# Four-layer trunk: convolution, feed-forward, gated recurrence and mixture of experts

A Trainium2 kernel in raw Bass, and a series of changes to it. Each change is traced through the code, then its result is given.

SP streams the weights in numbered pieces through the six-slot ring `raw`. For each piece ACT writes a high part into `w_hi`, DVE writes the remainder into `w_lo`, and PE multiplies high by high, high by low and low by high; `raw_loaded`, `hi_ready`, `lo_ready` and `piece_used` order the ring by piece count. Between layers ACT takes sums of squares and roots, DVE normalises and adds the residual into `h`, PE transposes the tokens into PSUM, and ACT and DVE split the result into `xt_hi` and `xt_lo`. The residual, norm and turn steps are counted per tile of 128 tokens by `source_ready`, `squares_ready`, `normed`, `turn_hi` and `turn_lo`. Each engine runs its own instruction stream, and the hand-overs between engines go through semaphores.

## The inputs

The reference program's inputs, by name, type and shape:

~~~text
x: float32 [1, 256, 1024]
norm_g: float32 [2, 4, 1024]
conv_w_in: float32 [1, 1024, 2048]
conv_b_in: float32 [1, 2048]
conv_dw_w: float32 [1, 31, 1024]
conv_dw_b: float32 [1, 1024]
conv_ln_g: float32 [1, 1024]
conv_ln_b: float32 [1, 1024]
conv_w_out: float32 [1, 1024, 1024]
conv_b_out: float32 [1, 1024]
hgrn_w_in: float32 [1, 1024, 4096]
hgrn_lower_bounds: float32 [2, 1024]
hgrn_norm_g: float32 [1, 128]
hgrn_w_out: float32 [1, 1024, 1024]
ffn_w_gu: float32 [1, 1024, 5632]
ffn_w_down: float32 [1, 2816, 1024]
moe_router: float32 [1, 1024, 8]
moe_w_gu: float32 [1, 8, 1024, 7168]
moe_w_down: float32 [1, 8, 3584, 1024]
~~~

## The kernel

This version passes the check below. Parts that the changes do not touch are left out, as marked.

~~~python
from contextlib import ExitStack
import concourse.bass as bass
from concourse import mybir
F32 = mybir.dt.float32
F32R = mybir.dt.float32r
I32 = mybir.dt.int32
U32 = mybir.dt.uint32
ACT = mybir.ActivationFunctionType
ALU = mybir.AluOpType
AX = mybir.AxisListType
P = 128
EPS = 1e-6
BANK = 512
PIECE = 2048
SCATTER_BANKS = (3, 4, 7, 2)
RAW_RING = 6
SPLIT_RING = 3
def trunk(nc, x, norm_g, conv_w_in, conv_b_in, conv_dw_w, conv_dw_b, conv_ln_g, conv_ln_b,
          conv_w_out, conv_b_out, hgrn_w_in, hgrn_lower_bounds, hgrn_norm_g, hgrn_w_out,
          ffn_w_gu, ffn_w_down, moe_router, moe_w_gu, moe_w_down, out):
    _, S, D = x.shape
    TT = S // P
    KT = D // P
    W = conv_dw_w.shape[1]
    FFN = ffn_w_down.shape[1]
    E = moe_router.shape[2]
    ED = moe_w_down.shape[2]
    HEADS = D // P
    HB = HEADS * TT
    FFN_CHUNK = 256
    FFN_STEPS = FFN // FFN_CHUNK
    MOE_CHUNK = 512
    MOE_STEPS = ED // MOE_CHUNK
    JOBS = 2 * E
    LEVELS = [64, 32, 16, 8, 4, 2, 1]
    assert TT == 2 and KT == 8 and FFN % FFN_CHUNK == 0 and ED % MOE_CHUNK == 0 and FFN_STEPS % 2 == 1
    CONV_IN = 0
    CONV_OUT = CONV_IN + 2 * D * KT * P // (P * PIECE)
    FFN0 = CONV_OUT + D * D // (P * PIECE)
    HGRN_QF = FFN0 + 3 * FFN_STEPS
    HGRN_VG = HGRN_QF + 2 * D * D // (P * PIECE)
    HGRN_OUT = HGRN_VG + 2 * D * D // (P * PIECE)
    MOE = HGRN_OUT + D * D // (P * PIECE)
    EXPERT_PIECES = 6 * MOE_STEPS
    EXPERT_TURNS = EXPERT_PIECES // RAW_RING
    with ExitStack() as ctx:
        def sb(name, shape, dt=F32):
            return ctx.enter_context(nc.sbuf_tensor(name, shape, dt))
        def sem(name):
            return ctx.enter_context(nc.semaphore(name))
# ... lines 51 to 95 left out
            def take(cls, n):
                cls.at += n
                assert cls.at <= 17408, cls.at
                return scratch[:, cls.at - n:cls.at]
# ... lines 100 to 138 left out
        psum = ctx.enter_context(nc.psum_tensor("psum", [P, 8, BANK], F32))
        LBD = hgrn_lower_bounds.shape[0]
        NG = 0
        B_IN = NG + 8 * KT
        DW_B = B_IN + 2 * KT
        LN_G = DW_B + KT
        LN_B = LN_G + KT
        LB = LN_B + KT
        ROWS0 = LB + LBD * KT
        TAPS = P
        HALF_W = (W + 1) // 2
        PE_CONV = (3, 5, 7)
        DVE_CONV = (0, 1, 2, 4, 6)
        def tap_col(w, k):
            a, b = divmod(w, HALF_W)
            return TAPS + a * (HALF_W * KT) + b * KT + k
        def group_bank(n):
            return 4 + 2 * (n % 2)
        def norm_no(n, t, pre):
            if n < 0:
                return t
            return TT + 2 * TT * n + (t if n == 3 else 2 * t + pre)
        raw_loaded = [sem(f"raw_loaded{i}") for i in range(RAW_RING)]
        hi_ready = sem("hi_ready")
        lo_ready = sem("lo_ready")
        piece_used = sem("piece_used")
        x_loaded = [sem(f"x_loaded{t}") for t in range(TT)]
        rows_loaded = sem("rows_loaded")
        small_loaded = sem("small_loaded")
        row_loaded = [sem(f"row_loaded{i}") for i in range(2)]
        row_used = [sem(f"row_used{i}") for i in range(2)]
        consts_ready = sem("consts_ready")
        cols_turned = sem("cols_turned")
        cols_ready = sem("cols_ready")
        lb_arg = sem("lb_arg")
        lb_exp = sem("lb_exp")
        dve_step = sem("dve_step")
        act_step = sem("act_step")
        squares_ready = sem("squares_ready")
# ... lines 178 to 248 left out
        block = ctx.enter_context(nc.Block())
        def bank(i, n=1):
            return psum[:, i:i + n, :].rearrange("p b c -> p (b c)")
        @block.sync
        def _(sp):
            def load(p, parts, turns=0):
                if p >= RAW_RING:
                    sp.wait_ge(lo_ready, turns * RAW_RING + (p - RAW_RING + 1))
                for dst, src in parts:
                    sp.dma_start(dst, src).then_inc(raw_loaded[p % RAW_RING], 32 // len(parts))
            def by_channel(p, w, k0, c0, c1=None):
                r = w.rearrange("(k p) n -> p k n", p=P)[:, k0:k0 + 4, :]
                d = raw[:, p % RAW_RING, :].rearrange("p (k n) -> p k n", k=4)
                if c1 is None:
                    return [(d, r[:, :, bass.ds(c0, 512)])]
                return [(d[:, :, 0:256], r[:, :, bass.ds(c0, 256)]), (d[:, :, 256:512], r[:, :, bass.ds(c1, 256)])]
            def by_row(p, w, r0):
                d = raw[:, p % RAW_RING, :].rearrange("p (k n) -> p k n", k=2)
                return [(d, w[bass.ds(r0, 2 * P), :].rearrange("(k p) n -> p k n", p=P))]
            for t in range(TT):
                sp.dma_start(h[:, t, :], x[0, t * P:(t + 1) * P, :]).then_inc(x_loaded[t], 16)
            first_group = [
                (0, B_IN, norm_g.rearrange("l n (k c) -> (l n k) c", c=P)),
                (B_IN, DW_B, conv_b_in.rearrange("l (k c) -> (l k) c", c=P)),
                (DW_B, LN_G, conv_dw_b.rearrange("l (k c) -> (l k) c", c=P)),
                (LN_G, LN_B, conv_ln_g.rearrange("l (k c) -> (l k) c", c=P)),
                (LN_B, LB, conv_ln_b.rearrange("l (k c) -> (l k) c", c=P)),
                (LB, ROWS0, hgrn_lower_bounds.rearrange("l (k c) -> (l k) c", c=P)),
            ]
            for a, b, src in first_group:
                sp.dma_start(prow[a:b, 0, :], src).then_inc(rows_loaded, 16)
            taps = conv_dw_w[0].rearrange("w (k c) -> (w k) c", c=P)
            sp.dma_start(prow[0:HALF_W * KT, 1, :], taps[0:HALF_W * KT, :]).then_inc(rows_loaded, 16)
            sp.dma_start(prow[0:(W - HALF_W) * KT, 2, :], taps[HALF_W * KT:W * KT, :]).then_inc(rows_loaded, 16)
            w = conv_w_in[0]
            order = [(c, kh) for c in range(4) for kh in range(2)]
            pieces = [by_channel(CONV_IN + n, w, 4 * kh, 256 * c, D + 256 * c) for n, (c, kh) in enumerate(order)]
            for p in range(CONV_OUT):
                load(p, pieces[p])
            for n in range(4):
                load(CONV_OUT + n, by_row(CONV_OUT + n, conv_w_out[0], 256 * n))
            gu, dn = ffn_w_gu[0], ffn_w_down[0]
            for kh in range(2):
                load(FFN0 + kh, by_channel(FFN0 + kh, gu, 4 * kh, 0, FFN))
            with sp.Fori(0, FFN_STEPS // 2) as i:
                for j in range(2):
# ... lines 295 to 326 left out
            with sp.Fori(0, E) as e:
                expert(e, e * EXPERT_TURNS)
            sp.wait_ge(tables_ready, 1)
            jobs = sp.value_load(jobs_n[0:1, 0:1], min_val=E, max_val=JOBS)
            with sp.If(jobs > E):
                with sp.Fori(0, E) as e:
                    expert(e, (e + E) * EXPERT_TURNS)
            for t in range(TT):
                sp.wait_ge(residual_ready, 3 * TT + t + 1)
                sp.dma_start(out[0, t * P:(t + 1) * P, :], h[:, t, :]).then_inc(out_stored, 16)
            sp.wait_ge(out_stored, TT * 16)
        @block.gpsimd
        def _(pool):
            nc.gpsimd.memset(eps[:], EPS)
            nc.gpsimd.memset(ones[:], 1.0).then_inc(consts_ready, 1)
            nc.gpsimd.iota(slot_i[:], pattern=[[1, P]], base=0, channel_multiplier=0)
            nc.gpsimd.iota(slot_p[:], pattern=[[0, 1]], base=0, channel_multiplier=1).then_inc(consts_ready, 1)
            pool.wait_ge(consts_ready, 2)
            nc.gpsimd.affine_select(out=ident[:], in_=ones[:], compare_op=ALU.is_equal, fill=0.0, base=0,
# ... lines 346 to 348 left out
            def load_row(i, src, n):
                if n:
                    pool.wait_ge(row_used[i], n)
                pool.dma_start(row[:, i, 0:src.shape[-1]], src.partition_broadcast(P)).then_inc(row_loaded[i], 16)
# ... lines 353 to 361 left out
        def _(pe):
            mm = nc.tensor.matmul
            def wait_hi(p, turns=0):
                pe.wait_ge(hi_ready, turns * RAW_RING + (p + 1))
            def wait_lo(p, turns=0):
                pe.wait_ge(lo_ready, turns * RAW_RING + (p + 1))
            def turn(n, t, src):
                pe.wait_ge(normed, TT * n + t + 1)
                for k in range(KT):
                    last = nc.tensor.transpose(psum[:, 2 * t + k // 4, (k % 4) * P:(k % 4 + 1) * P],
                                               src[:, t, k * P:(k + 1) * P], ident[:])
                    if k % 4 == 3:
                        last.then_inc(turned, 1)
            def tile_turned(n, t):
                pe.wait_ge(turn_lo, 4 * n + 2 * t + 2)
            def channel_out(p, kh, banks):
                for part, rhss in ((w_hi, (xt_hi, xt_lo)), (w_lo, (xt_hi,))):
                    (wait_hi if part is w_hi else wait_lo)(p)
                    wv = part[:, p % SPLIT_RING, :].rearrange("p (k n) -> p k n", k=4)
                    for kk in range(4):
                        for b in range(4):
                            for rhs in rhss:
                                first = kh == 0 and kk == 0 and b % 2 == 0 and part is w_hi and rhs is xt_hi
                                last = mm(psum[:, banks + b // 2, (b % 2) * S:(b % 2 + 1) * S],
                                          wv[:, kk, b * P:(b + 1) * P], rhs[:, 4 * kh + kk, :],
                                          start=first, stop=kh == 1 and kk == 3 and part is w_lo,
                                          skip_group_check=True)
                last.then_inc(piece_used, 1)
            def token_cols(p, kh, banks, tiles, turns=0, signal=piece_used):
                for part, lhss in ((w_hi, (xt_hi, xt_lo)), (w_lo, (xt_hi,))):
                    (wait_hi if part is w_hi else wait_lo)(p, turns)
                    wv = part[:, p % SPLIT_RING, :].rearrange("p (k n) -> p k n", k=4)
                    for kk in range(4):
# ... lines 395 to 399 left out
                if signal is not None:
                    last.then_inc(signal, 1)
            def token_rows(p, operands, banks, tiles, first, final, turns=0, signal=piece_used):
                for part in (w_hi, w_lo):
                    (wait_hi if part is w_hi else wait_lo)(p, turns)
                    wv = part[:, p % SPLIT_RING, :].rearrange("p (k n) -> p k n", k=2)
                    for kk in range(2):
                        for t in tiles:
                            for i, lhs in enumerate(operands(kk, t)[:2 if part is w_hi else 1]):
                                for half in range(2):
                                    last = mm(psum[:, banks + 2 * t + half, :], lhs,
                                              wv[:, kk, half * BANK:(half + 1) * BANK],
                                              start=first and kk == 0 and part is w_hi and i == 0,
                                              stop=final and kk == 1 and part is w_lo)
                if signal is not None:
                    last.then_inc(signal, 1)
            both = tuple(range(TT))
            def last_rows(p0, n0, count):
                for t in both:
                    for n in range(count):
                        done = piece_used if t else (tile_done if n == count - 1 else None)
                        token_rows(p0 + n0 + n, from_xt(2 * (n0 + n)), 4, (t,), False, n == count - 1, signal=done)
            def from_xt(k0):
                return lambda k, t: (xt_hi[:, k0 + k, t * P:(t + 1) * P], xt_lo[:, k0 + k, t * P:(t + 1) * P])
            pe.wait_ge(consts_ready, 4)
            pe.wait_ge(rows_loaded, 8 * 16)
            n = (W - HALF_W) * KT
            nc.tensor.transpose(psum[:, 4, 0:ROWS0], prow[0:ROWS0, 0, :], ident[0:ROWS0, 0:ROWS0])
            nc.tensor.transpose(psum[:, 4, P:P + HALF_W * KT], prow[0:HALF_W * KT, 1, :],
                                ident[0:HALF_W * KT, 0:HALF_W * KT])
            nc.tensor.transpose(psum[:, 4, P + HALF_W * KT:P + HALF_W * KT + n], prow[0:n, 2, :],
                                ident[0:n, 0:n]).then_inc(cols_turned, 1)
            def conv_taps(i):
                k = PE_CONV[i]
                pe.wait_ge(glu_out, k // 2 + 1)
                for w in range(W):
                    pe.wait_ge(diag_ready, W * i + w + 1)
                    mm(psum[:, 6 + i % 2, 0:S], diag[:, w, :], conv_u[:, k, w:w + S],
                       start=w == 0, stop=w == W - 1).then_inc(diag_used, 1)
            def channel_sum(k):
                if k in PE_CONV:
                    pe.wait_ge(tensor_conv_done, PE_CONV.index(k) + 1)
                else:
                    pe.wait_ge(conv_done, DVE_CONV.index(k) + 1)
                return mm(psum[:, 4, 0:S], ones[:], conv_y[:, k, :], start=k == 0, stop=k == KT - 1)
# ... lines 445 to 471 left out
            def ffn_turn(c):
                pe.wait_ge(ffn_hid, c + 1)
                for k in range(2):
                    for t in range(TT):
                        last = nc.tensor.transpose(psum[:, 2, k * S + t * P:k * S + (t + 1) * P],
                                                   hid[:, t * 256 + k * P:t * 256 + (k + 1) * P], ident[:])
                last.then_inc(ffn_turned, 1)
            def ffn_hidden(k, t):
                return ht_hi[:, k * S + t * P:k * S + (t + 1) * P], ht_lo[:, k * S + t * P:k * S + (t + 1) * P]
# ... lines 481 to 583 left out
            def moe_turn(n):
                pe.wait_ge(moe_hid, n + 2)
                for k in range(4):
                    last = nc.tensor.transpose(psum[:, 2, k * P:(k + 1) * P], hid[:, k * P:(k + 1) * P], ident[:])
                last.then_inc(moe_turned, 1)
            def slot_hidden(k0):
                return lambda k, t: (ht_hi[:, (k0 + k) * P:(k0 + k + 1) * P],
                                     ht_lo[:, (k0 + k) * P:(k0 + k + 1) * P])
# ... lines 592 to 609 left out
            def scatter(j):
                pe.wait_ge(y_ready, j + 1)
                pe.wait_ge(pick_t_ready, j + 1)
                for t in range(TT):
                    for half in range(2):
                        mm(psum[:, SCATTER_BANKS[2 * t + half], :], pick_t[:, t * P:(t + 1) * P],
                           ysb[:, half * BANK:(half + 1) * BANK], start=True, stop=True).then_inc(scattered, 1)
# ... lines 617 to 641 left out
        def _(act):
            fn = nc.scalar.activation
            warmed = [0]
            def hi(p, turns=0):
                act.wait_ge(raw_loaded[p % RAW_RING], turns * 32 + 32 * (p // RAW_RING + 1))
                if p >= SPLIT_RING:
                    act.wait_ge(piece_used, turns * RAW_RING + (p - SPLIT_RING + 1))
                fn(w_hi[:, p % SPLIT_RING, :], raw[:, p % RAW_RING, :], ACT.Copy).then_inc(hi_ready, 1)
            def load_table(func):
                fn(warm[:, warmed[0]:warmed[0] + 1], ones[:, 0:1], func)
                warmed[0] += 1
            def squares(t, src):
                fn(junk[:, t * D:(t + 1) * D], src, ACT.Square, accum_out=ssq[:, t:t + 1]).then_inc(squares_ready, 1)
            def row_root(n, t, pre):
                act.wait_ge(squares_ready, norm_no(n, t, pre) + 1)
                fn(root[:, t:t + 1], ssq[:, t:t + 1], ACT.Sqrt, scale=1.0 / D, bias=eps[:]).then_inc(root_ready, 1)
            def norm_roots(n, source):
                for t in range(TT):
                    if n == 0:
                        act.wait_ge(source_ready, t + 1)
                    elif n < 3:
                        act.wait_ge(tile_done, n + 1) if t == 0 else used((0, HGRN_QF - 1, MOE - 1)[n])
                    squares(t, source(t))
                    row_root(n, t, 0)
# ... lines 666 to 673 left out
                    if gain is None:
                        fn(xt_hi[:, 4 * kh:4 * kh + 4, tokens], bank(2 * t + kh).rearrange("p (k s) -> p k s", k=4),
                           ACT.Copy).then_inc(turn_hi, 4)
                    else:
                        for k in range(4 * kh, 4 * kh + 4):
                            fn(xt_hi[:, k, tokens], psum[:, 2 * t + kh, (k % 4) * P:(k % 4 + 1) * P], ACT.Copy,
                               scale=cols[:, gain + k:gain + k + 1]).then_inc(turn_hi, 1)
            def used(p):
                act.wait_ge(piece_used, p + 1)
            act.wait_ge(consts_ready, 4)
            load_table(ACT.Sqrt)
            for t in range(TT):
                act.wait_ge(x_loaded[t], 16)
                squares(t, h[:, t, :])
                row_root(-1, t, 1)
            hi(0)
            act.wait_ge(cols_ready, 1)
            for t in range(TT):
                turn_hi_part(0, t, NG)
            for p in range(1, 3):
                hi(p)
            load_table(ACT.Sigmoid)
            def build_diag(i, taps=range(W)):
                for w in taps:
                    if i:
                        act.wait_ge(diag_used, W * (i - 1) + w + 1)
                    col = tap_col(w, PE_CONV[i])
                    fn(diag[:, w, :], ident[:], ACT.Copy, scale=cols[:, col:col + 1]).then_inc(diag_ready, 1)
            def gate_sigmoid(c):
                used(2 * c + 1)
                if c >= 2:
                    act.wait_ge(glu_out, c - 1)
                for b in range(2):
                    k = 2 * c + b
                    fn(conv_sig[:, 2 * (c % 2) + b, :], psum[:, 2 * (c % 2) + 1, b * S:(b + 1) * S], ACT.Sigmoid,
                       bias=cols[:, B_IN + KT + k:B_IN + KT + k + 1]).then_inc(glu_sig, 1)
            def take_conv(i):
                k = PE_CONV[i]
                act.wait_ge(diag_used, W * (i + 1))
                fn(conv_y[:, k, :], psum[:, 6 + i % 2, 0:S], ACT.Identity,
                   bias=cols[:, DW_B + k:DW_B + k + 1]).then_inc(tensor_conv_done, 1)
            hi(3)
            gate_sigmoid(0)
# ... lines 717 to 736 left out
                fn(conv_sq[:, k, :], conv_y[:, k, :], ACT.Square).then_inc(conv_squared, 1)
            load_table(ACT.Sqrt)
            act.wait_ge(variance_ready, 1)
            fn(conv_t, conv_var, ACT.Sqrt).then_inc(conv_root, 1)
            load_table(ACT.Silu)
            for k in range(KT):
                act.wait_ge(conv_scaled, k + 1)
                fn(conv_sq[:, k, :], conv_y[:, k, :], ACT.Silu, scale=cols[:, LN_G + k:LN_G + k + 1],
                   bias=cols[:, LN_B + k:LN_B + k + 1]).then_inc(conv_act, 1)
                if k % 2:
                    act.wait_ge(conv_act, k + 1)
                    fn(xt_hi[:, k - 1:k + 1, :], conv_sq[:, k - 1:k + 1, :], ACT.Copy).then_inc(conv_hi, 1)
            hi(CONV_OUT + 3)
            hi(FFN0)
            load_table(ACT.Sqrt)
            norm_roots(0, lambda t: biased[:, t, :])
            turn_hi_part(1, 0, NG + 2 * KT)
            hi(FFN0 + 1)
            turn_hi_part(1, 1, NG + 2 * KT)
            act.wait_ge(lb_arg, 1)
            fn(lb_t[:, 2:4, :], lb_t[:, 0:2, :], ACT.Exp).then_inc(lb_exp, 1)
            load_table(ACT.Silu)
            def ffn_act(c, p):
                fn(act_sb.rearrange("p (t n) -> p t n", t=TT), psum[:, 0:TT, 0:FFN_CHUNK], ACT.Silu).then_inc(
                    ffn_silu, 1)
            def ffn_round(c):
                act.wait_ge(ffn_turned, c + 1)
                fn(ht_hi[:], bank(2), ACT.Copy).then_inc(ffn_ht_hi, 1)
            with act.Fori(0, FFN_STEPS // 2) as i:
                for j in range(2):
                    p = FFN0 + 2 + 3 * j
                    c = i * 2 + j
                    hi(p, i)
                    act.wait_ge(piece_used, i * RAW_RING + (p - 1))
                    act.wait_ge(piece_used, FFN0 + 2)
                    ffn_act(c, p)
                    hi(p + 1, i)
# ... lines 774 to 788 left out
            for c in range(4):
                used(HGRN_QF + 2 * c + 1)
                fn(hk[:, c * 512:(c + 1) * 512], bank(2 * (c % 2) + 1), ACT.Sigmoid).then_inc(qf_sig, 1)
                fn(hq[:, c * 512:(c + 1) * 512], bank(2 * (c % 2)), ACT.Sigmoid).then_inc(qf_sig, 1)
                for p in (HGRN_QF + 4 + 2 * c, HGRN_QF + 5 + 2 * c)[:2 * (c < 3)]:
                    hi(p)
# ... lines 795 to 800 left out
            def level(n):
                act.wait_ge(level_arg, n)
                fn(lev[n % 2], lev[n % 2], ACT.Exp).then_inc(level_exp, 1)
            level(1)
            for n in range(1, 8):
# ... lines 806 to 839 left out
            def moe_act(n, p, turns):
                act.wait_ge(piece_used, turns * RAW_RING + (p + 1))
                act.wait_ge(moe_hid, n + 1)
                fn(act_sb, bank(0), ACT.Silu).then_inc(moe_silu, 1)
            def moe_round(n):
                act.wait_ge(moe_turned, n + 1)
                fn(ht_hi[:], bank(2), ACT.Copy).then_inc(moe_ht_hi, 1)
            def gather_round(j):
                for b in range(2):
                    act.wait_ge(gathered, j * 2 + b + 1)
                    fn(xt_hi[:, 4 * b:4 * b + 4, 0:P], psum[:, 3 + b, :].rearrange("p (k s) -> p k s", k=4),
                       ACT.Copy).then_inc(xg_hi, 1)
            def take_output(j):
                act.wait_ge(piece_used, j * EXPERT_PIECES + MOE)
                fn(ysb, bank(5, 2), ACT.Copy).then_inc(y_ready, 1)
# ... lines 855 to 867 left out
                def turned_pick():
                    act.wait_ge(pick_turned, j + 1)
                    fn(pick_t, bank(7)[:, 0:TT * P], ACT.Copy).then_inc(pick_t_ready, 1)
# ... lines 871 to 887 left out
        def _(dve):
            v = nc.vector
            steps = [0]
            def step(ins):
                steps[0] += 1
                ins.then_inc(dve_step, 1)
                dve.wait_ge(dve_step, steps[0])
            def lo(p, turns=0):
                dve.wait_ge(hi_ready, turns * RAW_RING + (p + 1))
                v.tensor_tensor(w_lo[:, p % SPLIT_RING, :], raw[:, p % RAW_RING, :],
                                w_hi[:, p % SPLIT_RING, :].bitcast(F32), ALU.subtract).then_inc(lo_ready, 1)
            def inverse_root(r, va, ro, nw):
                step(v.reciprocal(ro, ro))
                step(v.tensor_tensor(nw, ro, ro, ALU.mult))
                step(v.tensor_tensor(nw, nw, va, ALU.mult))
                step(v.scalar_tensor_tensor(out=r, in0=nw, scalar=-3.0, in1=ro, op0=ALU.add, op1=ALU.mult))
            def row_factor(n, t, pre):
                one = slice(t, t + 1)
                dve.wait_ge(squares_ready, norm_no(n, t, pre) + 1)
                step(v.tensor_scalar(var[:, one], ssq[:, one], 1.0 / D, EPS, ALU.mult, ALU.add))
                dve.wait_ge(root_ready, norm_no(n, t, pre) + 1)
                inverse_root(rstd[:, one], var[:, one], root[:, one], newton[:, 0, one])
            def pre_norm(n, t):
                row_factor(n, t, 1)
                v.tensor_scalar(tok[:, t, :], h[:, t, :], rstd[:, t:t + 1], -0.5, ALU.mult, ALU.mult).then_inc(
                    normed, 1)
            def post_norm(n, t, src):
                dve.wait_ge(row_loaded[1], 16 * (n + 1))
                dve.wait_ge(squares_ready, norm_no(n, t, 0) + 1)
                v.scalar_tensor_tensor(out=tok[:, t, :], in0=src, scalar=-0.5, in1=row[:, 1, :],
                                       op0=ALU.mult, op1=ALU.mult).then_inc(gained, 1)
                row_factor(n, t, 0)
                dve.wait_ge(gained, TT * n + t + 1)
                v.scalar_tensor_tensor(out=h[:, t, :], in0=tok[:, t, :], scalar=rstd[:, t:t + 1],
                                       in1=h[:, t, :], op0=ALU.mult, op1=ALU.add).then_inc(residual_ready, 1)
                if t == TT - 1:
                    v.memset(tick[:], 0.0).then_inc(row_used[1], 1)
                dve.wait_ge(residual_ready, TT * n + t + 1)
            def turn_lo_part(n, t, gain):
                tokens = slice(t * P, (t + 1) * P)
                for kh in range(2):
                    dve.wait_ge(turn_hi, 4 * (4 * n + 2 * t + kh + 1))
                    four = slice(4 * kh, 4 * kh + 4)
                    if gain is None:
                        ins = v.tensor_tensor(xt_lo[:, four, tokens],
                                              bank(2 * t + kh).rearrange("p (k s) -> p k s", k=4),
                                              xt_hi[:, four, tokens].bitcast(F32), ALU.subtract)
                    else:
                        for k in range(4 * kh, 4 * kh + 4):
                            ins = v.scalar_tensor_tensor(
                                out=xt_lo[:, k, tokens], in0=psum[:, 2 * t + kh, (k % 4) * P:(k % 4 + 1) * P],
                                scalar=cols[:, gain + k:gain + k + 1], in1=xt_hi[:, k, tokens].bitcast(F32),
                                op0=ALU.mult, op1=ALU.subtract)
                    ins.then_inc(turn_lo, 1)
# ... lines 942 to 952 left out
            UNROLL = 6
# ... lines 954 to 963 left out
            def conv_part(i, part):
                k = DVE_CONV[i]
                even, odd = conv_y[:, k, :], conv_sq[:, k, :]
                if part == 0:
                    v.memset(odd, 0.0).then_inc(tap_added, 1)
                    v.tensor_scalar(even, conv_u[:, k, 0:S], cols[:, tap_col(0, k):tap_col(0, k) + 1],
                                    cols[:, DW_B + k:DW_B + k + 1], ALU.mult, ALU.add).then_inc(tap_added, 1)
                with dve.Fori(*((0, 3), (3, 5))[part]) as turn:
                    for u in range(UNROLL):
                        acc_buf = even if u % 2 else odd
                        dve.wait_ge(tap_added, turn * UNROLL + ((W + 1) * i + 1 + u))
                        v.scalar_tensor_tensor(
                            out=acc_buf, in0=conv_u[:, k, bass.ds(turn * UNROLL + (1 + u), S)],
                            scalar=cols[:, bass.ds(turn * (UNROLL * KT) + (TAPS + KT * (1 + u) + k), 1)],
                            in1=acc_buf, op0=ALU.mult, op1=ALU.add).then_inc(tap_added, 1)
                if part:
                    dve.wait_ge(tap_added, (W + 1) * (i + 1))
                    v.tensor_tensor(even, even, odd, ALU.add).then_inc(conv_done, 1)
            assert W == 5 * UNROLL + 1
            lo(3)
# ... lines 984 to 1007 left out
            dve.wait_ge(var_sum, 1)
            v.tensor_scalar(conv_var, psum[:, 5, 0:S], 1.0 / D, EPS, ALU.mult, ALU.add).then_inc(variance_ready, 1)
            dve.wait_ge(conv_root, 1)
            inverse_root(conv_r, conv_var, conv_t, conv_mean)
            for k in range(KT):
                v.scalar_tensor_tensor(out=conv_y[:, k, :], in0=conv_y[:, k, :], scalar=-0.5, in1=conv_r,
                                       op0=ALU.mult, op1=ALU.mult).then_inc(conv_scaled, 1)
            for n in range(4):
                dve.wait_ge(conv_hi, n + 1)
                pair = slice(2 * n, 2 * n + 2)
                v.tensor_tensor(xt_lo[:, pair, :], conv_sq[:, pair, :], xt_hi[:, pair, :].bitcast(F32),
                                ALU.subtract).then_inc(conv_lo, 1)
            lo(CONV_OUT + 3)
            lo(FFN0)
            dve.wait_ge(row_loaded[0], 16)
            for t in range(TT):
                dve.wait_ge(tile_done, 1) if t == 0 else dve.wait_ge(piece_used, CONV_OUT + 4)
                v.tensor_tensor(biased[:, t, :], bank(4 + 2 * t, 2), row[:, 0, :], ALU.add).then_inc(source_ready, 1)
                dve.wait_ge(source_ready, t + 1)
                if t:
                    v.memset(tick[:], 0.0).then_inc(row_used[0], 1)
                post_norm(0, t, biased[:, t, :])
                pre_norm(0, t)
            turn_lo_part(1, 0, NG + 2 * KT)
            lo(FFN0 + 1)
            turn_lo_part(1, 1, NG + 2 * KT)
            b0, b1 = cols[:, LB:LB + KT], cols[:, LB + KT:LB + 2 * KT]
            step(v.tensor_tensor(lb_t[:, 4, :], b0, b1, ALU.max))
            v.tensor_tensor(lb_t[:, 0, :], b0, lb_t[:, 4, :], ALU.subtract)
            v.tensor_tensor(lb_t[:, 1, :], b1, lb_t[:, 4, :], ALU.subtract).then_inc(lb_arg, 1)
            dve.wait_ge(lb_exp, 1)
            step(v.tensor_tensor(lb_t[:, 4, :], lb_t[:, 2, :], lb_t[:, 3, :], ALU.add))
            step(v.reciprocal(lb_t[:, 5, :], lb_t[:, 4, :]))
            step(v.tensor_tensor(lb_c[:, 0, :], lb_t[:, 3, :], lb_t[:, 5, :], ALU.mult))
            step(v.tensor_scalar(lb_c[:, 1, :], lb_c[:, 0, :], -1.0, 1.0, ALU.mult, ALU.add))
            dve.wait_ge(consts_ready, 4)
            xor_t, xor_f, mask_f = scratch[:, 15000:15128], scratch[:, 15128:15256], scratch[:, 15256:15384]
            step(v.tensor_copy(slot_id[:], slot_i[:]))
            step(v.tensor_tensor(xor_t.bitcast(I32), slot_i[:], slot_p[:].to_broadcast([P, P]), ALU.bitwise_xor))
            step(v.tensor_copy(xor_f, xor_t.bitcast(I32)))
            step(v.tensor_tensor(xor_f, xor_f, before[:], ALU.mult))
            for i, length in enumerate(LEVELS):
                step(v.tensor_scalar(mask_f, xor_f, float(length), None, ALU.is_ge))
                step(v.scalar_tensor_tensor(out=level_mask[:, i, :], in0=xor_f, scalar=float(2 * length),
                                            in1=mask_f, op0=ALU.is_lt, op1=ALU.mult))
            def ffn_mult(c):
                dve.wait_ge(ffn_silu, c + 1)
                v.tensor_tensor(hid.rearrange("p (t n) -> p t n", t=TT), psum[:, 0:TT, FFN_CHUNK:2 * FFN_CHUNK],
                                act_sb.rearrange("p (t n) -> p t n", t=TT), ALU.mult).then_inc(ffn_hid, 1)
            def ffn_rest(c):
                dve.wait_ge(ffn_ht_hi, c + 1)
                v.tensor_tensor(ht_lo[:], bank(2), ht_hi[:].bitcast(F32), ALU.subtract).then_inc(ffn_ht_lo, 1)
            with dve.Fori(0, FFN_STEPS // 2) as i:
                for j in range(2):
                    p = FFN0 + 2 + 3 * j
                    c = i * 2 + j
                    lo(p, i)
                    ffn_mult(c)
                    lo(p + 1, i)
                    lo(p + 2, i)
                    ffn_rest(c)
            lo(HGRN_QF - 1)
            ffn_mult(FFN_STEPS - 1)
            lo(HGRN_QF)
            ffn_rest(FFN_STEPS - 1)
            lo(HGRN_QF + 1)
            for t in range(TT):
                post_norm(1, t, bank(4 + 2 * t, 2))
                pre_norm(1, t)
            for t in range(TT):
                turn_lo_part(2, t, NG + 4 * KT)
            lo(HGRN_QF + 2)
            lo(HGRN_QF + 3)
            for c in range(4):
                part = slice(c * 512, (c + 1) * 512)
                dve.wait_ge(qf_sig, 2 * c + 1)
                for k in (2 * c, 2 * c + 1):
                    one = slice(k * S, (k + 1) * S)
                    ins = v.tensor_scalar(lev[0][:, one], hk[:, one], lb_c[:, 1, k:k + 1], lb_c[:, 0, k:k + 1],
                                          ALU.mult, ALU.add)
                ins.then_inc(forget_ready, 1)
                dve.wait_ge(forget_ready, c + 1)
                v.tensor_scalar(hk[:, part], lev[0][:, part], -1.0, 1.0, ALU.mult, ALU.add).then_inc(k_ready, 1)
                dve.wait_ge(qf_sig, 2 * c + 2)
                v.tensor_tensor(hq[:, part], bank(2 * (c % 2)), hq[:, part], ALU.mult).then_inc(q_ready, 1)
                for p in (HGRN_QF + 4 + 2 * c, HGRN_QF + 5 + 2 * c)[:2 * (c < 3)]:
                    lo(p)
# ... lines 1095 to 1102 left out
            def halves(buf, n):
                length = P if n == len(LEVELS) + 1 else LEVELS[n - 1]
                w = buf.rearrange("p (x two l) -> p x two l", two=2, l=length)
                return w[:, :, 0, :], w[:, :, 1, :], length
# ... lines 1107 to 1117 left out
            def level_mult(n):
                dve.wait_ge(level_exp, n)
                left, right, _ = halves(lev[n % 2], n)
                v.tensor_tensor(left, left, halves(hk, n)[0], ALU.mult)
                v.tensor_tensor(right, right, halves(hq, n)[1], ALU.mult).then_inc(level_factors, 1)
            def level_take(n):
# ... lines 1124 to 1131 left out
                elif n == len(LEVELS) + 1:
                    v.tensor_copy(s_cross, bank(group_bank(n), 2)).then_inc(level_taken, 1)
                else:
                    length = LEVELS[n - 1]
# ... lines 1136 to 1139 left out
                    src = bank(group_bank(n), 2).rearrange("p (b x l) -> p b x l", b=HB, l=length)
                    v.copy_predicated(dst, mask.to_broadcast([P, HB, blocks, length]), src).then_inc(level_taken, 1)
            level_diff(1)
            lo(HGRN_VG + 2)
# ... lines 1144 to 1152 left out
            dve.wait_ge(og_ready, 1)
            dve.wait_ge(row_loaded[0], 32)
            gain = row[:, 0:1, 0:P].to_broadcast([P, HB, P])
            by_head = "p (b c) -> p b c"
            step(v.scalar_tensor_tensor(out=hog.rearrange(by_head, b=HB), in0=hog.rearrange(by_head, b=HB),
                                        scalar=-0.5, in1=gain, op0=ALU.mult, op1=ALU.mult))
            v.memset(tick[:], 0.0).then_inc(row_used[0], 1)
            lo(HGRN_OUT)
            dve.wait_ge(row_used[0], 2)
            for t in range(TT):
                one = slice(t * HEADS, (t + 1) * HEADS)
                dve.wait_ge(o_squared, t + 1)
                step(v.tensor_reduce(var[:, one], hsq[:, t * D:(t + 1) * D].rearrange(by_head, b=HEADS), AX.X,
                                     ALU.add))
                v.tensor_scalar(var[:, one], var[:, one], 1.0 / P, EPS, ALU.mult, ALU.add).then_inc(
                    variance_ready, 1)
            for t in range(TT):
# ... lines 1170 to 1174 left out
                scale = rstd[:, one].rearrange("p (b a) -> p b a", a=1).to_broadcast([P, HEADS, P])
                step(v.tensor_tensor(hq[:, cut].rearrange(by_head, b=HEADS),
                                     bank(4 + 2 * t, 2).rearrange(by_head, b=HEADS), scale, ALU.mult))
                v.tensor_tensor(hq[:, cut], hq[:, cut], hog[:, cut], ALU.mult).then_inc(normed, 1)
            turn_lo_part(3, 0, None)
            lo(HGRN_OUT + 1)
            turn_lo_part(3, 1, None)
            lo(HGRN_OUT + 2)
            lo(HGRN_OUT + 3)
            dve.wait_ge(row_loaded[0], 48)
            for t in range(TT):
                post_norm(2, t, bank(4 + 2 * t, 2))
                row_factor(2, t, 1)
                step(v.tensor_scalar(rstd[:, t:t + 1], rstd[:, t:t + 1], -0.5, None, ALU.mult))
                v.scalar_tensor_tensor(out=mx[:, t, :], in0=h[:, t, :], scalar=rstd[:, t:t + 1],
                                       in1=row[:, 0, :], op0=ALU.mult, op1=ALU.mult).then_inc(normed, 1)
            dve.wait_ge(router_hi_ready, 1)
            v.tensor_tensor(router_lo[:], router[:], router_hi[:].bitcast(F32), ALU.subtract).then_inc(router_split, 1)
            v.memset(acc[:, :, :], 0.0).then_inc(acc_added, 1)
            v.memset(tick[:], 0.0).then_inc(moe_hid, 1)
            v.memset(pick_t, 0.0).then_inc(pick_t_ready, 1)
            for t in range(TT):
                turn_lo_part(4, t, None)
            dve.wait_ge(logits_done, 1)
            step(v.tensor_copy(logits[:], psum[:, 7, 0:TT * E].rearrange("p (t e) -> p t e", t=TT)))
            for t in range(TT):
                step(v.max(top[:, t, :], logits[:, t, :]))
                step(v.max_index(top_i[:, t, :], top[:, t, :], logits[:, t, :]))
            step(v.tensor_copy(top_f[:], top_i[:]))
            v.tensor_tensor(weight[:, 0, :], top[:, :, 1], top[:, :, 0], ALU.subtract).then_inc(gate_arg, 1)
            for t in range(TT):
                for rank in range(2):
                    step(v.tensor_scalar(chosen[:, rank, t, :], slot_id[:, 0:E], top_f[:, t, rank:rank + 1], None,
                                         ALU.is_equal))
            v.tensor_tensor(sel[:], chosen[:, 0, :, :], chosen[:, 1, :, :], ALU.add).then_inc(sel_ready, 1)
            dve.wait_ge(gate_exp, 1)
            step(v.tensor_scalar(weight[:, 2, :], weight[:, 1, :], 1.0, None, ALU.add))
# ... lines 1212 to 1227 left out
            step(v.tensor_scalar(busiest[:, 1:2], busiest[:, 0:1], float(P), float(E), ALU.is_gt, ALU.mult))
            v.tensor_scalar(jobs_n[:], busiest[:, 1:2], float(E), None, ALU.add).then_inc(tables_ready, 1)
            dve.wait_ge(tables_ready, 1)
            jobs = dve.value_load(jobs_n[0:1, 0:1], min_val=E, max_val=JOBS)
            def moe_mult(n, p, turns):
                dve.wait_ge(moe_silu, n + 1)
                dve.wait_ge(piece_used, turns * RAW_RING + (p + 1))
                v.tensor_tensor(hid, bank(1), act_sb, ALU.mult).then_inc(moe_hid, 1)
            def moe_rest(n):
                dve.wait_ge(moe_ht_hi, n + 1)
                v.tensor_tensor(ht_lo[:], bank(2), ht_hi[:].bitcast(F32), ALU.subtract).then_inc(moe_ht_lo, 1)
            def make_pick(j):
                for t in range(TT):
                    ins = v.tensor_scalar(pick[:, t, :], slot_id[:], slot_of[:, t, bass.ds(j, 1)], None, ALU.is_equal)
                ins.then_inc(pick_ready, 1)
            def gather_rest(j):
                for b in range(2):
                    dve.wait_ge(xg_hi, j * 2 + b + 1)
                    v.tensor_tensor(xt_lo[:, 4 * b:4 * b + 4, 0:P],
                                    psum[:, 3 + b, :].rearrange("p (k s) -> p k s", k=4),
                                    xt_hi[:, 4 * b:4 * b + 4, 0:P].bitcast(F32), ALU.subtract).then_inc(xg_lo, 1)
            def add_output(j):
                for t in range(TT):
                    for half in range(2):
# ... lines 1252 to 1255 left out
                        v.scalar_tensor_tensor(out=part, in0=bank(SCATTER_BANKS[i]),
                                               scalar=gate_of[:, t, bass.ds(j, 1)], in1=part,
                                               op0=ALU.mult, op1=ALU.add).then_inc(acc_added, 1)
            def moe_rest_step(n, turns, before_up=None, before_down=None):
                for p in range(4, 8):
# ... lines 1261 to 1274 left out
                def next_pick():
                    dve.wait_ge(pick_turned, j + 1)
                    make_pick(j + 1)
# ... lines 1278 to 1292 left out
_INS = ["x", "norm_g", "conv_w_in", "conv_b_in", "conv_dw_w", "conv_dw_b", "conv_ln_g", "conv_ln_b", "conv_w_out",
        "conv_b_out", "hgrn_w_in", "hgrn_lower_bounds", "hgrn_norm_g", "hgrn_w_out", "ffn_w_gu", "ffn_w_down",
        "moe_router", "moe_w_gu", "moe_w_down"]
def kernel(**inputs):
# ... lines 1297 to 1301 left out
    for name in _INS:
        a = np.ascontiguousarray(inputs[name])
        arrays[f"in_{name}"] = a
        args.append(nc.dram_tensor(f"in_{name}", a.shape, mybir.dt.from_np(a.dtype), kind="ExternalInput").ap())
    out = nc.dram_tensor("out", inputs["x"].shape, F32, kind="ExternalOutput").ap()
# ... lines 1307 to 1310 left out
~~~

## The check

Each version is built for the chip and then run in the instruction-level simulator with its race detector on. The run must end, and the outputs must be finite and agree with the reference within bounds. A version can fail by a data race (a PSUM bank conflict among them), a semaphore race, a deadlock, NaN or inf, wrong values, a read of memory that it has not written, or a refusal by the build. The simulator fills memory that was never written with NaN and refuses most reads of bytes that still belong to an earlier tile.

## Change 1, to the kernel above

~~~diff
--- before.py
+++ after.py
@@ -746,6 +746,8 @@
                 if k % 2:
                     act.wait_ge(conv_act, k + 1)
                     fn(xt_hi[:, k - 1:k + 1, :], conv_sq[:, k - 1:k + 1, :], ACT.Copy).then_inc(conv_hi, 1)
+            act.wait_ge(lb_arg, 1)
+            fn(lb_t[:, 2:4, :], lb_t[:, 0:2, :], ACT.Exp).then_inc(lb_exp, 1)
             hi(CONV_OUT + 3)
             hi(FFN0)
             load_table(ACT.Sqrt)
~~~

ACT gains a wait on `lb_arg` and an `Exp` over `lb_t` that raises `lb_exp`, ahead of `hi(CONV_OUT + 3)`, while the existing pair further down stays. Two things are to be checked: whether the second `Exp` leaves `lb_t[:, 2:4, :]` safe for the DVE reads behind `lb_exp`, and whether DVE raises `lb_arg` without needing anything ACT issues after the new wait.

The first `Exp` writes `lb_t[:, 2:4, :]` and raises `lb_exp` to 1. That meets `dve.wait_ge(lb_exp, 1)`, and DVE goes on to read `lb_t[:, 2, :]` and `lb_t[:, 3, :]`. The second `Exp` waits only for `lb_arg` at 1, which is then already met, and rewrites the same bytes while those reads may be under way. That is a data race, although the values are equal, but it needs ACT to get past the new wait.

DVE raises `lb_arg` on its subtraction into `lb_t[:, 1, :]`, and `lo(CONV_OUT + 3)` stands ahead of that line. `CONV_OUT` is 2 * 1024 * 8 / 2048 = 8, so this is piece 11 and its wait is for `hi_ready` at 12. Each `hi(p)` adds one, and the twelfth belongs to `hi(CONV_OUT + 3)`, which ACT now issues behind its wait for `lb_arg`.

ACT therefore waits for DVE, and DVE for ACT. PE's `wait_hi(p)` for piece 11 parks on the same count of 12. Neither `Exp` is ever issued, so the deadlock comes before the race.

Verdict: it deadlocks.

Result: the version deadlocked.

~~~text
DeadlockException: Deadlock detected!
simulate(): machine quiescent with 43 timeline(s) still parked — deadlock:
  core 0 I-1272: parked on DeviceAcquire { device: Engine { engine: PE, component: WAIT_STAGE }, role: OTHER, parts: DeviceParts { mask: 65535, mode: 0 } }
  core 0 I-1272: parked on SemWait { wait: SyncWait { sync_type: semaphore, id: 106, ant_name: Some("hi_ready"), wait_mode: sem_ge_imm, wait_value: Some(12), wait_reg: None }, receive_overhead_ns: 29 }
  core 0 I-1273: parked on DeviceAcquire { device: Engine { engine: PE, component: WAIT_STAGE }, role: OTHER, parts: DeviceParts { mask: 65535, mode: 0 } }
  core 0 I-1274: parked on DeviceAcquire { device: Engine { engine: PE, component: WAIT_STAGE }, role: OTHER, parts: DeviceParts { mask: 65535, mode: 0 } }
[cut]
~~~

## Change 2, to the kernel above

~~~diff
--- before.py
+++ after.py
@@ -162,7 +162,7 @@
         hi_ready = sem("hi_ready")
         lo_ready = sem("lo_ready")
         piece_used = sem("piece_used")
-        x_loaded = [sem(f"x_loaded{t}") for t in range(TT)]
+        x_loaded = sem("x_loaded")
         rows_loaded = sem("rows_loaded")
         small_loaded = sem("small_loaded")
         row_loaded = [sem(f"row_loaded{i}") for i in range(2)]
@@ -266,7 +266,7 @@
                 d = raw[:, p % RAW_RING, :].rearrange("p (k n) -> p k n", k=2)
                 return [(d, w[bass.ds(r0, 2 * P), :].rearrange("(k p) n -> p k n", p=P))]
             for t in range(TT):
-                sp.dma_start(h[:, t, :], x[0, t * P:(t + 1) * P, :]).then_inc(x_loaded[t], 16)
+                sp.dma_start(h[:, t, :], x[0, t * P:(t + 1) * P, :]).then_inc(x_loaded, 16)
             first_group = [
                 (0, B_IN, norm_g.rearrange("l n (k c) -> (l n k) c", c=P)),
                 (B_IN, DW_B, conv_b_in.rearrange("l (k c) -> (l k) c", c=P)),
@@ -683,7 +683,7 @@
             act.wait_ge(consts_ready, 4)
             load_table(ACT.Sqrt)
             for t in range(TT):
-                act.wait_ge(x_loaded[t], 16)
+                act.wait_ge(x_loaded, 16 * (t + 1))
                 squares(t, h[:, t, :])
                 row_root(-1, t, 1)
             hi(0)
~~~

The two per-tile `x_loaded` semaphores become one, which both loads of `h` increment by 16 and on which ACT waits for 16 and then 32. Two things are to be checked: whether `x_loaded` at 16 means that all of `h[:, 0, :]` has landed, and whether the DVE reads of `h` in `pre_norm` stay ordered behind the loads through `squares_ready`.

Both loads are issued from SP back to back, and each moves 128 partitions of `h`. The Trainium skill's page on DMA says that such a transfer is split over 16 engines, that each engine adds 1 once its own share has landed, and that with two DMAs in flight on one semaphore a wait for the first 16 can pass before the first DMA is complete. Ten increments from tile 0's load and six from tile 1's make 16 with part of tile 0 still missing. `act.wait_ge(x_loaded, 16 * (t + 1))` at t = 0 can thus be met by either load, and `squares(0, h[:, 0, :])` may read bytes that have not arrived. This is a semaphore race, and a hazard on the chip as well.

For `pre_norm`, `row_factor` waits for `squares_ready` at `norm_no(-1, t, 1) + 1`, which is t + 1. Count 2 comes from `squares(1, ...)`, issued behind `x_loaded` at 32, the full sum of both loads, so tile 1 is ordered. Count 1 comes from `squares(0, ...)`, which started behind the ambiguous 16. The chain to `h[:, 0, :]` inherits that fault.

Verdict: it fails with a semaphore race.

Result: the version failed with a semaphore race.

~~~text
SemaphoreRace: Activation (I-3240) waits for semaphore $109 x_loaded >= 16, which can be met by SP (I-52) (incremented it to 16) and also by SP (I-53) (incremented it to 32): on hardware the wait may pass after either.
~~~

## Change 3, to the kernel above

~~~diff
--- before.py
+++ after.py
@@ -1017,20 +1017,6 @@
                 pair = slice(2 * n, 2 * n + 2)
                 v.tensor_tensor(xt_lo[:, pair, :], conv_sq[:, pair, :], xt_hi[:, pair, :].bitcast(F32),
                                 ALU.subtract).then_inc(conv_lo, 1)
-            lo(CONV_OUT + 3)
-            lo(FFN0)
-            dve.wait_ge(row_loaded[0], 16)
-            for t in range(TT):
-                dve.wait_ge(tile_done, 1) if t == 0 else dve.wait_ge(piece_used, CONV_OUT + 4)
-                v.tensor_tensor(biased[:, t, :], bank(4 + 2 * t, 2), row[:, 0, :], ALU.add).then_inc(source_ready, 1)
-                dve.wait_ge(source_ready, t + 1)
-                if t:
-                    v.memset(tick[:], 0.0).then_inc(row_used[0], 1)
-                post_norm(0, t, biased[:, t, :])
-                pre_norm(0, t)
-            turn_lo_part(1, 0, NG + 2 * KT)
-            lo(FFN0 + 1)
-            turn_lo_part(1, 1, NG + 2 * KT)
             b0, b1 = cols[:, LB:LB + KT], cols[:, LB + KT:LB + 2 * KT]
             step(v.tensor_tensor(lb_t[:, 4, :], b0, b1, ALU.max))
             v.tensor_tensor(lb_t[:, 0, :], b0, lb_t[:, 4, :], ALU.subtract)
@@ -1050,6 +1036,23 @@
                 step(v.tensor_scalar(mask_f, xor_f, float(length), None, ALU.is_ge))
                 step(v.scalar_tensor_tensor(out=level_mask[:, i, :], in0=xor_f, scalar=float(2 * length),
                                             in1=mask_f, op0=ALU.is_lt, op1=ALU.mult))
+            lo(CONV_OUT + 3)
+            lo(FFN0)
+            dve.wait_ge(row_loaded[0], 16)
+            def add_bias(t):
+                dve.wait_ge(tile_done, 1) if t == 0 else dve.wait_ge(piece_used, CONV_OUT + 4)
+                v.tensor_tensor(biased[:, t, :], bank(4 + 2 * t, 2), row[:, 0, :], ALU.add).then_inc(source_ready, 1)
+                dve.wait_ge(source_ready, t + 1)
+            add_bias(0)
+            post_norm(0, 0, biased[:, 0, :])
+            add_bias(1)
+            v.memset(tick[:], 0.0).then_inc(row_used[0], 1)
+            pre_norm(0, 0)
+            post_norm(0, 1, biased[:, 1, :])
+            turn_lo_part(1, 0, NG + 2 * KT)
+            pre_norm(0, 1)
+            lo(FFN0 + 1)
+            turn_lo_part(1, 1, NG + 2 * KT)
             def ffn_mult(c):
                 dve.wait_ge(ffn_silu, c + 1)
                 v.tensor_tensor(hid.rearrange("p (t n) -> p t n", t=TT), psum[:, 0:TT, FFN_CHUNK:2 * FFN_CHUNK],
~~~

On DVE the `lb_c` and `level_mask` work moves ahead of `lo(CONV_OUT + 3)`, and the first residual's steps are interleaved across tiles through a new `add_bias`. Two things are to be checked: whether `turn_hi` for tile 0 is reached without `pre_norm(0, 1)`, and whether ACT reaches the `Exp` that raises `lb_exp` without any DVE instruction now behind the wait on it.

`turn_lo_part(1, 0, NG + 2 * KT)` waits for `turn_hi` at 20 and 24, tile 0's eight increments after the first sixteen. The transposes are those of `turn(1, 0, ...)`, which waits for `normed` at 3, the count that `pre_norm(0, 0)` raises. That call, `add_bias(1)` with `source_ready` 2, and `post_norm(0, 1, ...)` all stand in front. `pre_norm(0, 1)` raises `normed` to 4, the count of `turn(1, 1, ...)`, so this step, which now follows the call, serves tile 1.

The moved block contains `dve.wait_ge(lb_exp, 1)` and stands ahead of `lo(CONV_OUT + 3)` and `add_bias(0)`. On ACT the `Exp` that raises `lb_exp` follows `norm_roots(0, ...)`, which at t = 0 waits for `source_ready` at 1. That increment sits on the addition in `add_bias(0)`, behind DVE's wait. DVE needs ACT's `Exp`, and ACT cannot reach it without DVE's addition.

PE is caught too. `lo(CONV_OUT + 3)` is piece 11 and gives the twelfth `lo_ready`; `wait_lo` for that piece asks for 12 and the count stays at 11. All three engines stand still.

Verdict: it deadlocks.

Result: the version deadlocked.

~~~text
DeadlockException: Deadlock detected!
simulate(): machine quiescent with 56 timeline(s) still parked — deadlock:
  core 0 I-1281: parked on DeviceAcquire { device: Engine { engine: PE, component: WAIT_STAGE }, role: OTHER, parts: DeviceParts { mask: 65535, mode: 0 } }
  core 0 I-1281: parked on SemWait { wait: SyncWait { sync_type: semaphore, id: 107, ant_name: Some("lo_ready"), wait_mode: sem_ge_imm, wait_value: Some(12), wait_reg: None }, receive_overhead_ns: 29 }
  core 0 I-1282: parked on DeviceAcquire { device: Engine { engine: PE, component: WAIT_STAGE }, role: OTHER, parts: DeviceParts { mask: 65535, mode: 0 } }
  core 0 I-1283: parked on DeviceAcquire { device: Engine { engine: PE, component: WAIT_STAGE }, role: OTHER, parts: DeviceParts { mask: 65535, mode: 0 } }
[cut]
~~~
